# A change to a kernel

A Trainium2 kernel in raw Bass. Each change is traced through the code before it is run; then its result is given, and at the end why.

## The inputs

From the reference program:

~~~python
D_MODEL = 1024
BATCH = 1
SEQ = 256
DEPTH = 1
DEC_BATCH = 1
DEC_SEQ = 64
PAST_LEN = 256
CHUNK = 64
QBLOCK = 128
RMS_EPS = 1e-6
SSM_GROUPS = 32
SSM_GROUP_CH = 16
SSM_WIDTH = SSM_GROUPS * SSM_GROUP_CH
SSM_STATE = 64
DT_MIN = 0.001
DT_MAX = 0.1
MLA_HEADS = 8
QK_NOPE = 64
QK_ROPE = 32
QK_HEAD = QK_NOPE + QK_ROPE
V_HEAD = 64
Q_LORA = 384
KV_LORA = 256
ROPE_BASE = 10000.0
MLA_WIDTH = MLA_HEADS * V_HEAD
MEM_TOKENS = 256
MEM_HEADS = 4
MEM_HEAD = 128
MEM_WIDTH = MEM_HEADS * MEM_HEAD
N_BRANCHES = 3
IN_WIDTH = SSM_WIDTH + Q_LORA + KV_LORA + QK_ROPE + MEM_WIDTH + N_BRANCHES * D_MODEL
N_EXPERT_GROUPS = 4
EXPERTS_PER_GROUP = 8
N_EXPERTS = N_EXPERT_GROUPS * EXPERTS_PER_GROUP
TOP_K_IN_GROUP = 2
EXPERT_FF = 256
kernel_name = "hybrid_s5_mla_memxattn_hiermoe_stream_step"
~~~

The reference program's inputs, by name, type and shape:

~~~text
x_prompt: float32 [1, 256, 1024]
x_sample: float32 [1, 64, 1024]
cache_mla_ckv: float32 [1, 1, 256, 256]
cache_mla_kpe: float32 [1, 1, 256, 32]
cache_ssm_re: float32 [1, 1, 32, 64]
cache_ssm_im: float32 [1, 1, 32, 64]
cache_mem_k: float32 [1, 1, 256, 4, 128]
cache_mem_v: float32 [1, 1, 256, 4, 128]
mem_prompt: float32 [1, 256, 1024]
g_attn: float32 [1, 1024]
w_in: float32 [1, 1024, 4768]
ssm_a_re: float32 [1, 32, 64]
ssm_a_im: float32 [1, 32, 64]
ssm_log_dt: float32 [1, 32]
ssm_b_re: float32 [1, 32, 64, 16]
ssm_b_im: float32 [1, 32, 64, 16]
ssm_c_re: float32 [1, 32, 16, 64]
ssm_c_im: float32 [1, 32, 16, 64]
ssm_d: float32 [1, 512]
w_glu: float32 [1, 512, 2048]
g_qlat: float32 [1, 384]
w_uq: float32 [1, 384, 768]
g_kvlat: float32 [1, 256]
w_ukv: float32 [1, 256, 1024]
g_qn: float32 [1, 96]
g_kn: float32 [1, 96]
w_o_mla: float32 [1, 512, 1024]
g_mem: float32 [1, 1024]
w_mem_kv: float32 [1, 1024, 1024]
g_mqn: float32 [1, 128]
g_mkn: float32 [1, 128]
w_o_mem: float32 [1, 512, 1024]
w_out: float32 [1, 1024, 1024]
g_ffn: float32 [1, 1024]
w_rg: float32 [1, 1024, 4]
b_rg: float32 [1, 4]
w_re: float32 [1, 1024, 32]
b_re: float32 [1, 4, 8]
w_e1: float32 [1, 32, 1024, 256]
w_e3: float32 [1, 32, 1024, 256]
w_e2: float32 [1, 32, 256, 1024]
~~~

## The kernel

This version passes the check below. Parts that the changes do not touch are left out, as marked.

~~~python
import math
from contextlib import ExitStack
import numpy as np
import concourse.bass as bass
from concourse import mybir
F32 = mybir.dt.float32
I32 = mybir.dt.int32
ALU = mybir.AluOpType
ACT = mybir.ActivationFunctionType
AX = mybir.AxisListType
D = 1024
KD = D // 128
SEQ, DEC, PAST, MEMT = 256, 64, 256, 256
TOK = SEQ + DEC
TILES = [(0, 128), (128, 128), (256, 64)]
NT = len(TILES)
# ... lines 17 to 27 left out
NE, FF = NG * EPG, 256
B = 32
PAIRS, TEAM = NE // 2, 128 // B
TEAMS = NE // TEAM
# ... lines 32 to 36 left out
UPS, DOWNS = 7, 6
# ... lines 38 to 44 left out
def layout(parts):
    at, out = 0, {}
# ... lines 47 to 102 left out
KQ_UNITS = [("k", j, half) for j in range(5) for half in (0, 1)] + [("q", t, half) for t in range(NT) for half in (0, 1)]
# ... lines 104 to 131 left out
def middle():
# ... lines 133 to 232 left out
    put("last_y")
# ... lines 234 to 243 left out
LAST_WOUT = [("wout", 2, 0), ("wout", 2, 1), ("wout", 0, 2)]
SUMS = [(2, (0, 1)), (0, (0,)), (0, (1,)), (1, (0,)), (1, (1,))]
ADDS = sum(len(cs) for _, cs in SUMS)
# ... lines 247 to 255 stand in the diff
def emptier(unit):
    if unit[0] in ("mem", "mla"):
        return {"S": "act", "PT": "act", "O": "dve", "OT": "act"}[unit[1]]
    return "dve" if unit[0].startswith("out") else "act"
def units_in_order():
    out = [(("xT", t, g), ("dve", "act")[g]) for t in range(NT) for g in range(2)]
    out += [(("u", 0), "act"), ("par", "act")] + [(("u", m), "act") for m in range(1, 4)]
# ... lines 263 to 270 left out
UNIT_NO = {k: n for n, (k, _) in enumerate(UNITS)}
def last_use():
# ... lines 273 to 276 left out
    for g, (d0, nd) in enumerate(DGROUPS):
# ... lines 278 to 280 left out
    for g, (d0, nd) in enumerate(OGROUPS):
# ... lines 282 to 287 left out
NORM_NO = {k: n for n, k in enumerate(NORMS)}
NORM_WIDTH = {"x": D, "m": D, "ql": QL, "ck": KVL, "qm": MD, "mk": MD, "kq": QK, "f": D}
NORM_HEADS = {"x": 1, "m": 1, "ql": 1, "ck": 1, "qm": MH, "mk": MH, "kq": 4, "f": 1}
def norm_rows(key):
# ... lines 292 to 294 left out
    if kind == "kq":
        what, j, _ = KQ_UNITS[n]
        return KEYS[j][1] if what == "k" else TILES[j][1]
    return TILES[n][1]
class Steps:
    def __init__(self, eng, own):
        self.eng, self.own, self.count = eng, own, {}
    def mark(self, ins, sem=None, by=1):
        sem = self.own if sem is None else sem
        ins.then_inc(sem, by)
        self.count[sem] = self.count.get(sem, 0) + by
# ... lines 306 to 309 left out
def build(nc, a, o, scratch):
    ctx = ExitStack()
    with ctx:
# ... lines 313 to 325 left out
        (X,), _ = place(at0, ("X", [128, NT, D]))
        (cst, halves), at2 = place(at1, ("cst", [128, NCONST]), ("halves", [128, 4]))
        (sums, rstd, means), at3 = place(at2, ("sums", [128, len(NORMS), 4]), ("rstd", [128, len(NORMS), 4]), ("means", [128, len(NORMS), 4]))
        (hid, hidT, WG, tmp, rid_ov), _ = place(at2, ("hid", [128, 2, 128]), ("hidT", [128, 2, 128]), ("WG", [128, TOK]), ("tmp", [128, NT, 128]),
                                          ("rid_ov", [128, 2, NT]))
# ... lines 331 to 336 left out
        (gateB, turnt), turnt_end = place(at4, ("gateB", [128, KD, TOK]), ("turnt", [128, 2, 2, SEQ // 2]))
        (tab1, gx), gx_end = place(at3, ("tab1", [128, 2, TOK]), ("gx", [128, KD]))
        assert turnt_end <= at5 and gx_end <= at4
        (h2,), _ = place(at4, ("h2", [128, NT, D]))
        (qlat, ckv), at6 = place(at5, ("qlat", [128, NT, QL]), ("ckv", [128, 5, KVL + ROPE]))
        (gateA,), _ = place(at5, ("gateA", [128, KD, TOK]))
# ... lines 343 to 345 left out
        (yT,), _ = place(at5 + size([128, 2, D // 2]), ("yT", [128, KD, 128]))
        (yb, xg, S, Sg, xT), at_routes = place(at5, ("yb", [128, 2, D // 2]), ("xg", [128, D]), ("S", [128, NT, 128]), ("Sg", [128, NT, 128]),
# ... lines 348 to 357 left out
        (junk,), junk_end = place(at7, ("junk", [128, D], mybir.dt.bfloat16))
        (rs, ridg, ovf, ovi), routes_end = place(at_routes, ("rs", [128, 24, NT]), ("ridg", [128, 2, NT, TEAMS]), ("ovf", [1, 2, OV_TEAMS * TEAM]),
# ... lines 360 to 362 left out
        (mk, mv, qmem, mem, memT), at9 = place(at8, *memory, ("mem", [128, 2, D]), ("memT", [128, KD, MEMT]))
        at9 = at8 + 38912
        (mkT, qmT), _ = place(at8 + 22528, ("mkT", [128, 2, MH, MEMT]), ("qmT", [128, MH, TOK]))
        (ckT, qlT, V, kT), _ = place(at8, ("ckT", [128, 2, 576]), ("qlT", [128, 3, TOK]), ("V", [128, 5, 512]), ("kT", [128, H, 576]))
# ... lines 367 to 370 left out
        (trig, wB, wC, rotA, rotB, hS, tab0), at12 = place(
            at11, ("trig", [128, 2, GP, BASE]), ("wB", [128, 2, 4, 128]), ("wC", [128, 2, 4, 128]),
            ("rotA", [128, 2, TOK]), ("rotB", [128, 2, TOK]), ("hS", [128, 4, 2, TOK]), ("tab0", [128, 2, TOK]))
        tabs = (tab0, tab1)
        (finrow,), _ = place(at11, ("finrow", [GP, 4, 128]))
        (hT, oTmem, oTmla), at13 = place(at12, ("hT", [128, KD, TOK]), ("oTmem", [128, 4, TOK]), ("oTmla", [128, 4, TOK]))
        (gsmall,), _ = place(at12 + size(hT.shape) + size(oTmem.shape), ("gsmall", [128, QL + KVL + 2 * QK + 2 * MD]))
        late = max(at13, at8 + 4 * 16384 + 5 * 8192)
# ... lines 379 to 384 stand in the diff
        def crossed(t):
            return (crossed0, crossed1)[t // 2][:, t % 2, :]
        (s5raw, dtraw), _ = place(late + 10240, ("s5raw", [GP, 5, 128]), ("dtraw", [GP, 2]))
        E13, E2 = [None] * UPS, [None] * DOWNS
        at = at8
        for kind, n in (("up", 0), ("up", 1), ("down", 0), ("down", 1), ("up", 2), ("up", 3), ("down", 2), ("down", 3), ("down", 4)):
            if kind == "up":
                (E13[n],), at = place(at, (f"E13_{n}", [128, 2, KD, FF]))
            else:
                (E2[n],), at = place(at, (f"E2_{n}", [128, 2, D]))
        (E2[5], E13[4], E13[5], E13[6]), at15 = place(late, ("E2_5", [128, 2, D]), *[(f"E13_{n}", [128, 2, KD, FF]) for n in (4, 5, 6)])
        PS = ctx.enter_context(nc.psum_tensor("PS", [128, 8, 512], F32))
        BU, YB, FIRST_ROWS = 5, 7, 5
        LAST_RANKS = len(UNITS) % RING
        def const(name, rows_=128):
            x, y = CONST[name] if name in CONST else EARLY[name]
            return (cst if name in CONST else early)[0:rows_, x:y]
        ident = const("ident")
# ... lines 403 to 408 left out
        names = """x0_loaded x1_loaded x2_loaded x_again gx_loaded params_loaded ident_loaded const_loaded early_loaded warm_ready gains_loaded mem_loaded s5_loaded cache_loaded
            gffn_loaded router_loaded psum_full emptied_act emptied_dve sums_ready rstd_ready h_ready mem_ready
            s5_raw_ready s5_scaled s5_mag_ready s5_reduced s5_sin_ready s5_den s5_rden s5_padded s5_angles s5_trig turn_tables
            bu_full bu_free h_state y_full y_skipped y_square y_inner y_tanh z_ready finals_copied finals_full
            finals_out ql_ready ck_ready qm_ready mk_ready scores_max kq_ready gcol_ready gcol_loaded merged h2_ready
# ... lines 414 to 420 stand in the diff
        down_loaded = [sem(f"down_loaded{i}") for i in range(DOWNS)]
        def bank(key):
            return PS[:, UNIT_NO[key] % RING, :]
# ... lines 424 to 431 left out
        def chunk_source(name):
# ... lines 433 to 447 left out
            if name.startswith("gate"):
                c = C_GATE + D * {"A": BRANCH_A, "B": BRANCH_B, "C": BRANCH_C}[name[4]] + 128 * d0
# ... lines 450 to 453 left out
            if name.startswith("glu"):
                w = a["w_glu"][0].rearrange("(k p) n -> p k n", p=128)
                n = 128 * nd
                return [(dst[:, :, 0:n], w[:, :, 128 * d0:128 * d0 + n]),
                        (dst[:, :, n:2 * n], w[:, :, D + 128 * d0:D + 128 * d0 + n])]
# ... lines 459 to 469 left out
        def _(sp):
            st = Steps(sp, None)
            stored = []
            def store(dst, src):
                stored.append(st.mark(sp.dma_start(dst, src), s["stored"], 16))
# ... lines 475 to 500 left out
            for n, name in enumerate(("ssm_b_re", "ssm_b_im")):
# ... lines 502 to 504 left out
            for n, name in enumerate(("ssm_c_re", "ssm_c_im")):
# ... lines 506 to 510 left out
            for n, name in enumerate(("g_kn", "g_qn")):
# ... lines 512 to 523 left out
            for t in range(2):
                sp.wait_ge(s["mk_ready"], t + 1)
                sp.wait_ge(*emptied_at(UNIT_NO["mv1", t]))
                store(o["mem_k"][128 * t:128 * t + 128, :], mk[:, 0, t, :])
                store(o["mem_v"][128 * t:128 * t + 128, :], mv[:, 0, t, :])
            for n in range(CHUNK_NO["gateC0"], CHUNK_NO["uq"] + 1):
                load_chunk(n)
            for t, (f, n) in enumerate(TILES):
                sp.wait_ge(s["ck_ready"], t + 1)
                j = KEY_OF_TILE[t]
                store(o["ckv_p"][f:f + n, :] if t < 2 else o["ckv_s"], ckv[0:n, j, 0:KVL])
                store(o["kpe_p"][f:f + n, :] if t < 2 else o["kpe_s"], ckv[0:n, j, KVL:])
# ... lines 536 to 538 left out
            for t, (f, n) in enumerate(TILES):
                sp.dma_start(X[0:n, t, :], xp[f:f + n, :] if t < 2 else xs).then_inc(s["x_again"], 16)
            sp.wait_ge(s["h_state"], GP)
            sp.dma_start(grow[:], a["g_ffn"][0].partition_broadcast(128)).then_inc(s["gffn_loaded"], 16)
            sp.wait_ge(s["finals_out"], 1)
# ... lines 544 to 550 stand in the diff
                for j0, j1 in ((0, 2),) if e < NE - 1 else ((0, 1), (1, 2)):
                    sp.dma_start(E2[e % DOWNS][:, j0:j1, :], e2_src[:, e, j0:j1, :])                        .then_inc(down_loaded[e % DOWNS] if j0 == 0 else s["last_down_loaded"], 16)
            def done(key):
# ... lines 554 to 562 left out
            load_up(0)
            load_down(0)
            load_chunk(CHUNK_NO["glu1"])
            load_up(1)
            load_down(1)
            load_chunk(CHUNK_NO["glu2"])
            st.after(stored[-1])
            load_up(2)
            load_up(3)
            load_chunk(CHUNK_NO["wout0"])
            done(("outB", KD - 1))
            load_down(2)
            load_chunk(CHUNK_NO["wout1"])
            load_chunk(CHUNK_NO["wout2"])
            load_down(3)
            load_down(4)
            sp.wait_ge(s["merged"], KD)
            load_down(5)
            done(LAST_WOUT[NT - 1])
# ... lines 582 to 595 stand in the diff
                sp.wait_ge(s["y_mm"], PAIRS)
                with sp.Fori(0, OV_TEAMS) as i:
                    sp.wait_ge(s["ov_done"], i + 1)
                    for b in range(TEAM):
                        e = sp.value_load(ovi[0:1, bass.ds(TEAM * i + b, 1)], min_val=0, max_val=NE - 1)
                        for n in range(2):
                            sp.dma_start(E13[b][:, n, :, :], e13_src[n][:, bass.ds(e, 1), :, :].rearrange("p e k n -> p (e k) n"))\
# ... lines 603 to 614 stand in the diff
            mm = nc.tensor.matmul
            def begin(key):
                n = UNIT_NO[key]
# ... lines 618 to 628 left out
            def warmed(times):
                for _ in range(times):
                    mm(PS[:, YB, 0:256], wB[:, 0, 0, :], wB[:, 0, 1:3, :], start=True, stop=True)
# ... lines 632 to 634 left out
            for t, (f, n) in enumerate(TILES):
                for g in range(2):
                    pe.wait_ge(s["h_ready"], 2 * t + g + 1)
                    out = begin(("xT", t, g))
                    for k in range(4):
                        ins = nc.tensor.transpose(out[:, k * n:k * n + n], Hn[0:n, t, 4 * g + k::KD], ident[0:n, 0:n])
                    end(ins)
                    warmed(((0, 2), (0, 1), (1, 2))[t][g])
            def feature_major(key, w, cols, rhs, kt):
                out = begin(key)
                for k in range(kt):
                    ins = mm(out[:, 0:TOK], w[:, k, cols:cols + 128], rhs[:, k, :], start=(k == 0), stop=(k == kt - 1))
                end(ins)
            def token_major(key, w, c0, cols, lhs, f, n, kt, blocks=None):
                out = begin(key)
                for k in range(kt):
                    if blocks is not None:
                        pe.wait_ge(blocks, k + 1)
                    for r, part in column_parts(n, cols):
                        ins = mm(out[r:r + n, 0:part.stop - part.start], lhs[:, k, f:f + n], w[:, k, c0 + part.start:c0 + part.stop],
# ... lines 655 to 700 left out
            def s5_turn(q):
# ... lines 702 to 708 left out
                mm(PS[:, BU + 1, 0:TOK], wB[x:x + 32, 1, t, :], crossed(t)[x:x + 32], start=True, stop=True).then_inc(s["bu_full"], 1)
# ... lines 710 to 727 left out
            def attention(kind, units, step, m):
# ... lines 729 to 744 left out
                    if step == "S":
                        for x in range(nh):
                            for c in range(parts):
# ... lines 748 to 750 left out
                                else:
                                    k0 = 0 if t < 2 else 256
# ... lines 753 to 755 left out
                    elif step == "PT":
                        emptied((kind, "S", m))
                        at = 0
# ... lines 759 to 764 left out
                    else:
                        emptied((kind, "PT", m))
                        dv = MD if mem_ else VH
                        for x in range(nh):
                            for b, rows_ in enumerate(kb):
                                for c in range(parts):
                                    h = h0 + nh * c + x
                                    at = 128 * (x * len(kb) + b) + n * c
# ... lines 773 to 796 left out
            def latents_up(m):
                what, j, half = KQ_UNITS[m]
# ... lines 799 to 806 left out
            def heads_transposed(m):
                what, j, half = KQ_UNITS[m]
# ... lines 809 to 867 left out
            def first_ranks():
                pe.wait_ge(s["onehot_ready"], 1)
                pe.wait_ge(s["const_loaded"], 16)
                mm(PS[:, YB, 0:NE], const("upper"), both[:, 0, :], start=True, stop=True).then_inc(s["rank_full"], 1)
            def next_ranks():
                pe.wait_ge(s["onehot_ready"], 2)
                mm(PS[:, YB, NE:2 * NE], const("upper"), both[:, 1, :], start=True, stop=False)
                mm(PS[:, YB, NE:2 * NE], const("ones"), both[:, 0, :], start=False, stop=True).then_inc(s["rank_full"], 1)
                for t in range(NT - 1):
                    mm(PS[:, LAST_RANKS, 0:2 * NE], const("ones"), both[:, t:t + 1, :].broadcast_to([128, 2, NE]), start=(t == 0), stop=False)
            def last_ranks():
                pe.wait_ge(s["onehot_ready"], NT)
                mm(PS[:, LAST_RANKS, 0:NE], const("upper", DEC), both[0:DEC, 2, :], start=False, stop=False)
                mm(PS[:, LAST_RANKS, NE:2 * NE], const("ones", DEC), both[0:DEC, 2, :], start=False, stop=True).then_inc(s["rank_full"], 1)
# ... lines 882 to 930 left out
            def row_transposes(full):
                for k in range(KD):
                    ins = nc.tensor.transpose(PS[:, k // 4, 128 * (k % 4):128 * (k % 4) + 128], xg[:, k::KD], ident)
# ... lines 934 to 938 left out
            def weight_transposes(full):
                for t, (f, n) in enumerate(TILES):
                    ins = nc.tensor.transpose(PS[:, 7, f:f + n], Sg[0:n, t, :], ident[0:n, 0:n])
                ins.then_inc(full, 1)
            def spread(g):
                pe.wait_ge(s["gated"], g + 1)
                if g > 0:
                    pe.wait_ge(s["sum_added"], added_by(len(SUMS) * (g - 1) + 3))
                weight_transposes(s["weights_full"])
            def up(p):
                for e in (2 * p, 2 * p + 1):
                    pe.wait_ge(up_loaded[e % UPS], 32 * (e // UPS + 1))
                pe.wait_ge(s["xt_ready"], 2 * (p // 2) + 1)
                if p >= 2:
                    pe.wait_ge(s["hid_ready"], p - 1)
# ... lines 954 to 961 stand in the diff
                for n, slot in enumerate(slots):
                    for j in range(2):
                        r = 64 * n + B * j
                        ins = mm(PS[r:r + B, 2 + par, 0:FF], xT[:, k, place_ + B * n:place_ + B * n + B],
                                 E13[slot][:, :, k, 128 * j:128 * j + 128], start=(k == 0), stop=(k == KD - 1))
                return ins
            def hid_transpose(p):
                par = p % 2
# ... lines 970 to 972 left out
                nc.tensor.transpose(PS[:, 4, 0:128], hid[:, par, :], ident).then_inc(s["ht_full"], 1)
            def down(p):
                for e in (2 * p, 2 * p + 1):
                    pe.wait_ge(down_loaded[e % DOWNS], 16 * (e // DOWNS + 1))
                pe.wait_ge(s["ht_ready"], p + 1)
                if p > 0:
                    pe.wait_ge(s["y_dve"], p)
                    pe.wait_ge(s["y_act"], p)
                second = (s["last_down_loaded"], 16) if p == PAIRS - 1 else None
                down_products([(2 * p + n) % DOWNS for n in range(2)], p % 2, second).then_inc(s["y_mm"], 1)
            def down_products(slots, par, second=None):
                for j in range(2):
                    if j == 1 and second is not None:
                        pe.wait_ge(*second)
                    for c in range(2):
                        for n, slot in enumerate(slots):
                            r = 64 * c + B * n
                            ins = mm(PS[r:r + B, 5, :], hidT[:, par, 64 * n + B * j:64 * n + B * j + B],
                                     E2[slot][:, j, 512 * c:512 * c + 512], start=(j == 0), stop=(j == 1))
                return ins
            def sum_products(n):
                t, cs = SUMS[n % len(SUMS)]
                f, rows_ = TILES[t]
                for c in cs:
                    r = 64 * c if len(cs) > 1 else 0
                    ins = mm(PS[r:r + rows_, sum_bank(n), :], WG[:, f:f + rows_], yb[:, c, :], start=True, stop=True)
                return ins
            def add_team(g, ns):
                for n in ns:
                    m = len(SUMS) * g + n
                    if n == 0:
                        pe.wait_ge(s["weights_ready"], g + 1)
                        pe.wait_ge(s["y_dve"], 2 * g + 2)
# ... lines 1006 to 1020 stand in the diff
                    choose(p // 2 + 1)
                hid_transpose(p)
                if p > 0 and p % 2 == 0:
                    add_team(p // 2 - 1, range(3, len(SUMS)))
                elif p % 2 == 1 and p < PAIRS - 1:
# ... lines 1026 to 1035 stand in the diff
                    rows_done(0, s["ov_rows_full"])
                    pe.wait_ge(s["ov_rows_ready"], 2 * i + 2)
                    row_transposes(s["ov_xt_full"])
# ... lines 1039 to 1042 left out
                    for h in range(2):
# ... lines 1044 to 1047 left out
                        nc.tensor.transpose(PS[:, 4, 0:128], hid[:, h, :], ident).then_inc(s["ov_ht_full"], 1)
# ... lines 1049 to 1051 left out
                        down_products([2 * h, 2 * h + 1], h).then_inc(s["ov_y_mm"], 1)
                    pe.wait_ge(s["ov_weights_ready"], i + 1)
                    pe.wait_ge(s["ov_y_dve"], 2 * i + 2)
                    for n in range(len(SUMS)):
                        if n >= 2:
                            pe.wait_ge(s["ov_added"], ADDS * i + added_by(n - 2))
                        sum_products(n).then_inc(s["ov_sum_full"], 1)
        @block.scalar
        def _(act):
            st = Steps(act, s["act_step"])
            fn = nc.scalar.activation
# ... lines 1063 to 1066 left out
            def empty(dst, src, func=ACT.Copy, **kw):
                return st.mark(fn(dst, src, func, **kw), s["emptied_act"])
            def empty_rows(dst, src, n):
                parts = column_parts(n, dst.free_size())
                return [st.mark(fn(dst[:, part], src[r:r + n, 0:part.stop - part.start], ACT.Copy),
                                s["emptied_act"] if part.stop == dst.free_size() else None) for r, part in parts]
            def sumsq(key, srcs, *after):
                n = norm_rows(key)
                st.after(*after)
                for h, src in enumerate(srcs):
# ... lines 1077 to 1097 left out
            def s5_functions():
                act.wait_ge(s["s5_scaled"], 1)
                fn(s5tmp[:, 2, :], s5tmp[:, 0, :], ACT.Exp).then_inc(s["s5_mag_ready"], 1)
                act.wait_ge(s["s5_reduced"], 1)
                fn(s5tmp[:, 5, :], s5tmp[:, 4, :], ACT.Sin).then_inc(s["s5_sin_ready"], 1)
                fn(s5tmp[:, 6, :], s5tmp[:, 4, :], ACT.Sin, scale=0.5).then_inc(s["s5_sin_ready"], 1)
# ... lines 1104 to 1178 left out
            def query_latents(t):
                f, n = TILES[t]
                if t == 0:
                    act.wait_ge(s["stored"], 16 * 10)
# ... lines 1183 to 1186 left out
            def latents_up(m):
                what, j, half = KQ_UNITS[m]
# ... lines 1189 to 1206 left out
            def heads_transposed(m):
                what, j, half = KQ_UNITS[m]
# ... lines 1209 to 1218 left out
            def y_squared(t):
# ... lines 1220 to 1222 left out
                fn(gelu[:, t % 2, :], uT[:, t, :], ACT.Square).then_inc(s["y_square"], 1)
            def y_tanh(t):
                act.wait_ge(s["y_inner"], t + 1)
                fn(gelu[:, t % 2, :], gelu[:, t % 2, :], ACT.Tanh, scale=math.sqrt(2 / math.pi)).then_inc(s["y_tanh"], 1)
            run = {"mkT": memory_keys, "qmT": memory_queries, "qlT": query_latents, "ckT": key_latents, "kq": latents_up,
                   "kqT": heads_transposed, "s5T": s5_operand, "finals": last_states, "z0": y_squared, "z2": y_tanh}
            for kind, *which in MIDDLE:
# ... lines 1230 to 1233 left out
                elif kind.startswith("gate"):
                    if (kind, which[0]) == ("gateA", 0):
                        act.wait_ge(s["stored"], 16 * 10)
                    dst = {"A": gateA, "B": gateB, "C": mergedT}[kind[-1]]
                    empty(dst[:, which[0], :], full((kind, which[0]))[:, 0:TOK], ACT.Tanh, scale=0.5)
                elif kind in CHUNK_NO:
                    projection(kind, *which)
            for d in range(KD):
# ... lines 1242 to 1244 left out
                empty(gsig[:, d % 2, :], src[:, 0:TOK], ACT.Tanh, scale=0.5)
            for t, (f, n) in enumerate(TILES):
                act.wait_ge(*emptied_at(UNIT_NO[LAST_WOUT[t]]))
                sumsq(("f", t), [X[0:n, t, :]])
# ... lines 1249 to 1251 left out
            fn(ex4[:, 1], ex4[:, 0], ACT.Exp).then_inc(s["logits_exp"], 1)
            act.wait_ge(s["logits_in"], 2)
            fn(rs[:, 5, :], rs[:, 4, :], ACT.Exp).then_inc(s["logits_exp"], 1)
            def copies(g, full, dst, ready, *after, banks=0):
                for h in range(2):
# ... lines 1257 to 1259 left out
                    fn(dst[:, 512 * h:512 * h + 512], PS[:, banks + h, :], ACT.Copy).then_inc(ready, 1)
            xT_flat = xT[:].rearrange("p k n -> p (k n)")
            def row_copies(g):
                copies(g, s["rows_full"], xg, s["rows_ready"], *([(s["xt_full"], 2 * g)] if g > 0 else []),
                       banks=0 if g > 0 else FIRST_ROWS)
            def x_copies(g):
                copies(g, s["xt_full"], xT_flat, s["xt_ready"], *([(s["ab_full"], 2 * g)] if g > 0 else []))
            def weight_copy(g):
                act.wait_ge(s["weights_full"], g + 1)
# ... lines 1269 to 1274 stand in the diff
                if p >= 2:
                    act.wait_ge(s["ht_full"], p - 1)
                fn(hid[:, par, :], PS[:, 2 + par, 0:128], ACT.Tanh, scale=0.5).then_inc(s["tanh_ready"], 1)
            def y_copy(p):
# ... lines 1279 to 1285 stand in the diff
                gate(p)
                if p % 2 == 0:
                    weight_copy(p // 2)
                elif p < PAIRS - 1:
                    row_copies(p // 2 + 1)
# ... lines 1291 to 1296 stand in the diff
                    act.wait_ge(s["ov_rows_full"], 2 * i + 2)
                    for h in range(2):
                        fn(xg[:, 512 * h:512 * h + 512], PS[:, h, :], ACT.Copy).then_inc(s["ov_rows_ready"], 1)
                    act.wait_ge(s["ov_xt_full"], 2 * i + 2)
                    for h in range(2):
                        fn(xT_flat[:, 512 * h:512 * h + 512], PS[:, h, :], ACT.Copy).then_inc(s["ov_xt_ready"], 1)
                    act.wait_ge(s["ov_weights_full"], i + 1)
                    fn(WG[:], PS[:, 7, 0:TOK], ACT.Copy).then_inc(s["ov_weights_ready"], 1)
                    for h in range(2):
                        act.wait_ge(s["ov_ab"], 2 * i + h + 1)
                        fn(hid[:, h, :], PS[:, 2 + h, 0:128], ACT.Tanh, scale=0.5).then_inc(s["ov_tanh"], 1)
        @block.vector
        def _(dve):
            st = Steps(dve, s["dve_step"])
# ... lines 1311 to 1321 left out
            def scaled_heads(rows_, key, heads, gain, ready):
                n = norm_rows(key)
                r = norm(key)
                for h in range(heads):
                    ins = V_.scalar_tensor_tensor(rows_[:, h, :], rows_[:, h, :], r[:, h:h + 1], gain[0:n], ALU.mult, ALU.mult)
# ... lines 1327 to 1330 left out
            def x_rows(t, g):
                n = TILES[t][1]
                dst, src = (x[0:n, t, :].rearrange("p (i k) -> p i k", k=KD)[:, :, 4 * g:4 * g + 4] for x in (Hn, X0))
                V_.tensor_scalar(dst, src, norm(("x", t)), None, ALU.mult).then_inc(s["h_ready"], 1)
            def x_copy(t):
                f, n = TILES[t]
                src = full(("xT", t, 0))[:, 0:4 * n].rearrange("p (k n) -> p k n", k=4)
                st.mark(V_.tensor_tensor(hT[:, 0:4, f:f + n], src, gx[:, 0:4, None].broadcast_to([128, 4, n]), ALU.mult), s["emptied_dve"])
            for n, x in enumerate((0.625, -0.375)):
# ... lines 1340 to 1361 left out
            while n < BASE:
# ... lines 1363 to 1365 left out
                c0, s0 = cosT[:, :, 0:n], sinT[:, :, 0:n]
# ... lines 1367 to 1428 left out
            def attention(kind, units, step, m):
# ... lines 1430 to 1437 left out
                if step == "S":
                    src = full((kind, "S", m))[:, 0:nh * nk]
                    heads = src.rearrange("p (h k) -> p h k", h=nh)
                    if kind == "mla" and t < 2:
                        mask = const(f"mask{t}")[0:n, None, :].broadcast_to([n, nh, nk])
                        link(V_.scalar_tensor_tensor(heads, heads, SCALE_MLA, mask, ALU.mult, ALU.add))
                        V_.tensor_reduce(w[:, 0, 0:nh], heads, AX.X, ALU.max, negate=True).then_inc(s["scores_max"], 1)
# ... lines 1445 to 1475 left out
            def heads_up(m):
                what, j, half = KQ_UNITS[m]
# ... lines 1478 to 1670 left out
            st.mark(V_.tensor_tensor(ridg[:], wide(home, TEAMS), const("teams")[:, None, None, :].broadcast_to([128, 2, NT, TEAMS]),
# ... lines 1672 to 1675 left out
            st.mark(V_.tensor_reduce(nb, ncmp[:], AX.X, ALU.add))
            link(V_.tensor_reduce(j2, jcmp[:], AX.X, ALU.add))
# ... lines 1678 to 1686 left out
            link(V_.scalar_tensor_tensor(rid, ex2, float(B), rank2, ALU.mult, ALU.add))
            link(V_.tensor_tensor(ovcmp[:], incl[0:1, None, :].broadcast_to([1, NOV, NE]),
                                  const("iota")[0:1, 0:NOV, None].broadcast_to([1, NOV, NE]), ALU.is_le))
            link(V_.tensor_reduce(ovf[:, 0, 0:NOV], ovcmp[:], AX.X, ALU.add))
# ... lines 1691 to 1695 left out
            link(V_.tensor_reduce(first, filled, AX.X, ALU.add))
            V_.tensor_copy(ovi[:, OV_TEAMS * TEAM:], first).then_inc(s["ov_ready"], 1)
            st.mark(V_.tensor_scalar(rid_ov[:], rid, float(NE * B), None, ALU.subtract))
            dve.sem_inc(s["ov_done"], 1)
            def hidden(p):
                dve.wait_ge(s["tanh_ready"], p + 1)
                hidden_products(p % 2, s["dve_moe"], p, s["hid_ready"])
            def hidden_products(par, half, n, ready):
                h, ab = hid[:, par, :], PS[:, 2 + par, :]
                V_.scalar_tensor_tensor(h, h, 1.0, ab[:, 0:128], ALU.add, ALU.mult).then_inc(half, 1)
                dve.wait_ge(half, n + 1)
                V_.tensor_tensor(h, h, ab[:, 128:256], ALU.mult).then_inc(ready, 1)
            def hid_copy(p):
                par = p % 2
                dve.wait_ge(s["ht_full"], p + 1)
                if p >= 2:
                    dve.wait_ge(s["y_mm"], p - 1)
                V_.tensor_copy(hidT[:, par, :], PS[:, 4, 0:128]).then_inc(s["ht_ready"], 1)
            def y_copy(p):
# ... lines 1715 to 1721 stand in the diff
                dve.wait_ge(s["gated"], g)
                x = ridg[:, :, :, g:g + 1]
                choose(x, range(NT))
                weigh(x)
            def sums_of(n):
                t, cs = SUMS[n % len(SUMS)]
                rows_ = TILES[t][1]
                for c in cs:
                    r = 64 * c if len(cs) > 1 else 0
                    x = X[0:rows_, t, 512 * c:512 * c + 512]
                    yield V_.tensor_tensor(x, x, PS[r:r + rows_, sum_bank(n), :], ALU.add)
            def add_team(g, ns):
                for n in ns:
                    m = len(SUMS) * g + n
                    dve.wait_ge(s["sum_full"], m + 1)
                    for ins in sums_of(m):
                        ins.then_inc(s["sum_added"], 1)
            for p in range(PAIRS):
                if p % 2 == 1 and p < PAIRS - 1:
                    next_team(p // 2 + 1)
                hidden(p)
                if p > 0 and p % 2 == 0:
                    add_team(p // 2 - 1, range(3))
                hid_copy(p)
                if p > 0 and p % 2 == 0:
                    add_team(p // 2 - 1, range(3, len(SUMS)))
# ... lines 1748 to 1756 stand in the diff
                    for t in range(NT):
                        first_places(t, x).then_inc(s["ov_step"], 1)
                    dve.wait_ge(s["ov_step"], OV_STEPS * i + 3)
                    for t in range(NT):
                        all_places(t, x).then_inc(s["ov_chosen"], 1)
                    for k in range(2):
                        for t in range(NT):
                            gated_places(k, t, x).then_inc(s["ov_step"], 1)
                    dve.wait_ge(s["ov_step"], OV_STEPS * i + 9)
                    all_gated().then_inc(s["ov_gated"], 1)
                    V_.tensor_scalar(rid_ov[:], rid_ov[:], 128.0, None, ALU.subtract).then_inc(s["ov_step"], 1)
                    for h in range(2):
                        dve.wait_ge(s["ov_tanh"], 2 * i + h + 1)
                        hidden_products(h, s["ov_half"], 2 * i + h, s["ov_hid"])
                        dve.wait_ge(s["ov_ht_full"], 2 * i + h + 1)
                        V_.tensor_copy(hidT[:, h, :], PS[:, 4, 0:128]).then_inc(s["ov_ht_ready"], 1)
                        dve.wait_ge(s["ov_y_mm"], 2 * i + h + 1)
                        V_.tensor_copy(yb[64 * h:64 * h + 64, 0, :], PS[0:64, 5, :]).then_inc(s["ov_step"], 1)
                        V_.tensor_copy(yb[64 * h:64 * h + 64, 1, :], PS[64:128, 5, :]).then_inc(s["ov_y_dve"], 1)
                    dve.wait_ge(s["ov_step"], OV_STEPS * i + OV_STEPS)
                    dve.wait_ge(s["ov_y_dve"], 2 * i + 2)
                    for n in range(len(SUMS)):
                        dve.wait_ge(s["ov_sum_full"], len(SUMS) * i + n + 1)
                        for ins in sums_of(n):
                            ins.then_inc(s["ov_added"], 1)
                    dve.wait_ge(s["ov_added"], ADDS * i + ADDS)
                    dve.sem_inc(s["ov_done"], 1)
        @block.gpsimd
        def _(pool):
            st = Steps(pool, s["pool_step"])
# ... lines 1787 to 1789 left out
            def norms(first, last):
                for n in range(first, last):
                    key = NORMS[n]
                    rows_, heads = norm_rows(key), NORM_HEADS[key[0]]
                    pool.wait_ge(s["sums_ready"], n + 1)
                    link(g_.tensor_scalar(means[0:rows_, n, 0:heads], sums[0:rows_, n, 0:heads], 1.0 / NORM_WIDTH[key[0]], EPS, ALU.mult, ALU.add))
                    g_.tensor_tensor(rstd[0:rows_, n, 0:heads], means[0:rows_, n, 0:heads], halves[0:rows_, 0:heads], ALU.pow)\
# ... lines 1797 to 1801 left out
            pool.wait_ge(*emptied_at(UNIT_NO["par"]))
# ... lines 1803 to 1809 left out
            c1 = 6.28125
# ... lines 1811 to 1853 left out
            def turn_tables(q):
# ... lines 1855 to 1867 left out
                g_.tensor_copy(T[:, :, SEQ:TOK], T[:, :, 0:DEC]).then_inc(s["turn_tables"], 1)
# ... lines 1869 to 1902 left out
~~~

## The check

Each version is built for the chip and then run in the instruction-level simulator with its race detector on. The run must end, and the outputs must be finite and agree with the reference within bounds. A version can fail by a data race, a semaphore race, a deadlock, NaN or inf, wrong values, a read of memory that it has not written, or a refusal by the build. The simulator fills memory that was never written with NaN and refuses most reads of bytes that still belong to an earlier tile. The race detector takes semaphore waits and drains, with what follows from them, as order. Queue order serves between TensorE's matmuls and transposes, except in the row-tile case below; on another engine it does not order a compute instruction's write after an earlier compute instruction's read, whatever the distance. It also counts as data races, when nothing orders them, two engines on one PSUM bank and 32-partition quadrant, reads included; two matmuls from different row tiles of one tiling mode into one bank and quadrant; and two Pool instructions in which different Q7 cores both read or both write the same 16 partitions, the cores being counted from each operand's start partition. A wait on an engine's compute instruction covers its earlier compute instructions. Most reads of SBUF or PSUM bytes last written under another tensor's name are refused, padding included.

## Change 1, to the kernel above

~~~diff
--- before.py
+++ after.py
@@ -247,9 +247,11 @@
 OV_STEPS = 3 + 6 + 1 + 2
 def added_by(n):
     return ADDS * (n // len(SUMS)) + sum(len(cs) for _, cs in SUMS[:n % len(SUMS) + 1])
-LAST_SUMS = len(SUMS) * (TEAMS - 1)
 def sum_bank(m):
-    return (6, 7, 0, 1, 2)[m - LAST_SUMS] if m >= LAST_SUMS else 6 + m % len(SUMS) % 2
+    return 6 + m % len(SUMS) % 2
+LAST_TILES = (2, 0, 1)
+LAST_BANKS = {(2, 0): (6, 0), (2, 1): (6, 64), (0, 0): (7, 0), (0, 1): (0, 0), (1, 0): (1, 0), (1, 1): (2, 0)}
+LAST_K = 6
 MIDDLE = middle()
 NOT_UNITS = ("turn_in", "turn_scan", "turn_back", "norm_qm", "norm_mk", "norm_kq", "norm_ql", "norm_ck",
              "z0", "z1", "z2", "z3", "last_y", "finals")
@@ -379,6 +381,7 @@
         (uT, gelu, mtmp, mergedT, *W), at14 = place(late, ("uT", [128, 4, TOK]), ("gelu", [128, 2, TOK]), ("mtmp", [128, 2, TOK]),
                                                     ("mergedT", [128, KD, TOK]), *[(f"W{i}", [128, WSLOT]) for i in range(WSLOTS)])
         gsig = gelu
+        last_rows, last_weights = xg[:, 0:512], xg[0:64, 512:512 + TOK]
         (crossed0,), crossed_end = place(at4 + size(bbar.shape) + size(btmp.shape), ("crossed0", [128, 2, TOK]))
         (crossed1,), _ = place(late + size(uT.shape) + size(gelu.shape), ("crossed1", [128, 2, TOK]))
         assert crossed_end <= at4 + 10240
@@ -414,7 +417,7 @@
             router_ready logits_in logits_exp onehot_ready rank_full chosen ov_ready gated rows_full rows_ready weights_full weights_ready xt_full xt_ready
             ab_full tanh_ready hid_ready ht_full ht_ready y_mm y_dve y_act sum_full sum_added
             ov_w ov_chosen ov_gated ov_rows_full ov_rows_ready ov_weights_full ov_weights_ready ov_xt_full ov_xt_ready ov_ab ov_tanh ov_hid ov_ht_full ov_ht_ready ov_y_mm ov_y_dve ov_sum_full
-            ov_added ov_step ov_done stored pe_passed act_step dve_step pool_step dve_moe ov_half last_up_loaded last_down_loaded""".split()
+            ov_added ov_step ov_done stored pe_passed act_step dve_step pool_step dve_moe ov_half last_up_loaded last_down_loaded weights_moved last_y last_full last_act last_dve""".split()
         s = {n: sem(n) for n in names}
         chunk_loaded = [sem(f"chunk_loaded{i}") for i in range(WSLOTS)]
         up_loaded = [sem(f"up_loaded{i}") for i in range(UPS)]
@@ -544,7 +547,7 @@
             for n, name in enumerate(("sre_p", "sim_p", "sre_s", "sim_s")):
                 store(o[name], finrow[:, n, :])
             def load_up(e):
-                for k0, k1 in ((0, KD),) if e < NE - 1 else ((0, KD // 2), (KD // 2, KD)):
+                for k0, k1 in ((0, KD),) if e < NE - 1 else ((0, LAST_K), (LAST_K, KD)):
                     for n in range(2):
                         sp.dma_start(E13[e % UPS][:, n, k0:k1, :], e13_src[n][:, e, k0:k1, :])                            .then_inc(up_loaded[e % UPS] if k0 == 0 else s["last_up_loaded"], 16)
             def load_down(e):
@@ -582,14 +585,18 @@
             for e in range(4, UPS):
                 load_up(e)
             for p in range(PAIRS):
-                if 2 * p + UPS < NE:
+                ups, downs = (range(2 * p + n, min(2 * p + 2 + n, NE)) for n in (UPS, DOWNS))
+                if ups:
                     sp.wait_ge(s["ab_full"], p + 1)
-                    for e in range(2 * p, min(2 * p + 2, NE - UPS)):
-                        load_up(e + UPS)
-                if 2 * p + DOWNS < NE:
+                for e in ups:
+                    if e != NE - 2:
+                        load_up(e)
+                if downs:
                     sp.wait_ge(s["y_mm"], p + 1)
-                    for e in range(2 * p, min(2 * p + 2, NE - DOWNS)):
-                        load_down(e + DOWNS)
+                for e in downs:
+                    load_down(e)
+                if NE - 2 in ups:
+                    load_up(NE - 2)
             sp.wait_ge(s["ov_ready"], 2)
             teams = sp.value_load(ovi[0:1, OV_TEAMS * TEAM:], min_val=0, max_val=OV_TEAMS)
             with sp.If(teams > 0):
@@ -603,12 +610,12 @@
                                 .then_inc(s["ov_w"], 16)
                         sp.dma_start(E2[b][:], e2_src[:, bass.ds(e, 1), :, :].rearrange("p e k n -> p (e k) n")).then_inc(s["ov_w"], 16)
                 sp.wait_ge(s["ov_done"], OV_TEAMS + 1)
-            for n, (t, cs) in enumerate(SUMS):
+            for i, t in enumerate(LAST_TILES):
                 f, rows_ = TILES[t]
-                sp.wait_ge(s["sum_added"], added_by(len(SUMS) * (TEAMS - 1) + n))
                 dst = o["y_p"][f:f + rows_, :] if t < 2 else o["y_s"]
-                c0, c1 = 512 * cs[0], 512 * cs[-1] + 512
-                store(dst[:, c0:c1], X[0:rows_, t, c0:c1])
+                for c, by in enumerate(("last_act", "last_dve")):
+                    sp.wait_ge(s[by], i + 1)
+                    store(dst[:, 512 * c:512 * c + 512], X[0:rows_, t, 512 * c:512 * c + 512])
             st.after(stored[-1])
         @block.tensor
         def _(pe):
@@ -954,8 +961,8 @@
                 for k in range(KD):
                     if k == 4:
                         pe.wait_ge(s["xt_ready"], 2 * (p // 2) + 2)
-                        if p == PAIRS - 1:
-                            pe.wait_ge(s["last_up_loaded"], 32)
+                    if (p, k) == (PAIRS - 1, LAST_K):
+                        pe.wait_ge(s["last_up_loaded"], 32)
                     ins = up_products(k, [(2 * p + n) % UPS for n in range(2)], 64 * (p % 2), p % 2)
                 ins.then_inc(s["ab_full"], 1)
             def up_products(k, slots, place_, par):
@@ -1006,15 +1013,42 @@
                         pe.wait_ge(s["y_act"], 2 * g + 2)
                         if g > 0:
                             pe.wait_ge(s["sum_added"], ADDS * g)
-                    if n >= 2 and m < LAST_SUMS:
+                    if n >= 2:
                         pe.wait_ge(s["sum_added"], added_by(m - 2))
                     sum_products(m).then_inc(s["sum_full"], 1)
+            def last_place(t, c):
+                bank_, r = LAST_BANKS[t, c]
+                return PS[r:r + TILES[t][1], bank_, :]
+            def rows_so_far():
+                pe.wait_ge(s["sum_added"], ADDS * (TEAMS - 1))
+                pe.wait_ge(s["weights_ready"], TEAMS)
+                for t in LAST_TILES:
+                    n = TILES[t][1]
+                    mm(last_place(t, 0), ident[0:n, 0:n], X[0:n, t, 0:512], start=True, stop=False)
+            def add_last_but_one(t, c):
+                f, n = TILES[t]
+                mm(last_place(t, c), WG[0:64, f:f + n], yb[0:64, c, :], start=(c == 1), stop=False)
+            def add_last():
+                pe.wait_ge(s["weights_moved"], 1)
+                pe.wait_ge(s["last_y"], 2)
+                for t in LAST_TILES:
+                    f, n = TILES[t]
+                    for c, weights in enumerate((last_weights[:, f:f + n], WG[64:128, f:f + n])):
+                        mm(last_place(t, c), weights, last_rows[64 * c:64 * c + 64, :], start=False, stop=True).then_inc(s["last_full"], 1)
             x_transposes(0)
             for p in range(PAIRS):
                 if p == PAIRS - 1:
                     pe.wait_ge(s["ov_ready"], 2)
                     teams = pe.value_load(ovi[0:1, OV_TEAMS * TEAM:], min_val=0, max_val=OV_TEAMS)
+                    rows_so_far()
+                    pe.wait_ge(s["y_dve"], PAIRS - 1)
+                    pe.wait_ge(s["y_act"], PAIRS - 1)
+                    for t in LAST_TILES[0:2]:
+                        for c in range(2):
+                            add_last_but_one(t, c)
                 up(p)
+                if p == PAIRS - 1:
+                    add_last_but_one(LAST_TILES[2], 0)
                 if p > 0 and p % 2 == 0:
                     add_team(p // 2 - 1, range(3))
                 elif p % 2 == 1 and p < PAIRS - 1:
@@ -1026,10 +1060,13 @@
                     x_transposes(p // 2 + 1)
                 if p % 2 == 0:
                     spread(p // 2)
+                if p == PAIRS - 1:
+                    add_last_but_one(LAST_TILES[2], 1)
                 down(p)
-            add_team(TEAMS - 1, range(len(SUMS)))
+            add_last()
             with pe.If(teams > 0):
-                pe.wait_ge(s["sum_added"], ADDS * TEAMS)
+                pe.wait_ge(s["last_act"], NT)
+                pe.wait_ge(s["last_dve"], NT)
                 with pe.Fori(0, OV_TEAMS) as i:
                     pe.wait_ge(s["ov_chosen"], NT * i + NT)
                     pe.sem_inc(s["pe_passed"], 1)
@@ -1269,6 +1306,8 @@
                 if g > 0:
                     act.wait_ge(s["sum_full"], len(SUMS) * g)
                 fn(WG[:], PS[:, 7, 0:TOK], ACT.Copy).then_inc(s["weights_ready"], 1)
+                if g == TEAMS - 1:
+                    fn(last_weights, PS[64:128, 7, 0:TOK], ACT.Copy).then_inc(s["weights_moved"], 1)
             def gate(p):
                 par = p % 2
                 act.wait_ge(s["ab_full"], p + 1)
@@ -1279,7 +1318,10 @@
                 act.wait_ge(s["y_mm"], p + 1)
                 if p >= 2 and p % 2 == 0:
                     act.wait_ge(s["sum_full"], len(SUMS) * (p // 2))
-                fn(yb[64 * (p % 2):64 * (p % 2) + 64, 1, :], PS[64:128, 5, :], ACT.Copy).then_inc(s["y_act"], 1)
+                if p == PAIRS - 1:
+                    fn(last_rows[:, 256:512], PS[:, 5, 256:512], ACT.Copy).then_inc(s["last_y"], 1)
+                else:
+                    fn(yb[64 * (p % 2):64 * (p % 2) + 64, 1, :], PS[64:128, 5, :], ACT.Copy).then_inc(s["y_act"], 1)
             row_copies(0)
             x_copies(0)
             for p in range(PAIRS):
@@ -1291,6 +1333,11 @@
                     x_copies(p // 2 + 1)
                 y_copy(p)
             act.wait_ge(s["ov_ready"], 2)
+            for i, t in enumerate(LAST_TILES):
+                bank_, r = LAST_BANKS[t, 0]
+                n = TILES[t][1]
+                act.wait_ge(s["last_full"], 2 * i + 2)
+                fn(X[0:n, t, 0:512], PS[r:r + n, bank_, :], ACT.Copy).then_inc(s["last_act"], 1)
             teams = act.value_load(ovi[0:1, OV_TEAMS * TEAM:], min_val=0, max_val=OV_TEAMS)
             with act.If(teams > 0):
                 with act.Fori(0, OV_TEAMS) as i:
@@ -1715,7 +1762,10 @@
                 dve.wait_ge(s["y_mm"], p + 1)
                 if p >= 2 and p % 2 == 0:
                     dve.wait_ge(s["sum_full"], len(SUMS) * (p // 2))
-                V_.tensor_copy(yb[64 * (p % 2):64 * (p % 2) + 64, 0, :], PS[0:64, 5, :]).then_inc(s["y_dve"], 1)
+                if p == PAIRS - 1:
+                    V_.tensor_copy(last_rows[:, 0:256], PS[:, 5, 0:256]).then_inc(s["last_y"], 1)
+                else:
+                    V_.tensor_copy(yb[64 * (p % 2):64 * (p % 2) + 64, 0, :], PS[0:64, 5, :]).then_inc(s["y_dve"], 1)
             def next_team(g):
                 dve.wait_ge(s["rows_full"], 2 * g)
                 dve.wait_ge(s["weights_full"], g)
@@ -1748,9 +1798,14 @@
                 y_copy(p)
             dve.wait_ge(s["ov_ready"], 2)
             teams = dve.value_load(ovi[0:1, OV_TEAMS * TEAM:], min_val=0, max_val=OV_TEAMS)
-            add_team(TEAMS - 1, range(len(SUMS)))
+            for i, t in enumerate(LAST_TILES):
+                bank_, r = LAST_BANKS[t, 1]
+                n = TILES[t][1]
+                dve.wait_ge(s["last_full"], 2 * i + 2)
+                V_.tensor_tensor(X[0:n, t, 512:D], X[0:n, t, 512:D], PS[r:r + n, bank_, :], ALU.add).then_inc(s["last_dve"], 1)
             with dve.If(teams > 0):
-                dve.wait_ge(s["sum_added"], ADDS * TEAMS)
+                dve.wait_ge(s["last_act"], NT)
+                dve.wait_ge(s["last_dve"], NT)
                 with dve.Fori(0, OV_TEAMS) as i:
                     dve.wait_ge(s["ov_done"], i + 1)
                     x = rid_ov[:, :, :, None]
~~~

### Trace

1. Hunks in order.
 - `sum_bank` is now always 6/7. `LAST_TILES`, `LAST_BANKS` (banks 6, 7, 0, 1, 2) and `LAST_K = 6` are new.
 - `last_rows = xg[:, 0:512]` and `last_weights = xg[0:64, 512:832]` are views of `xg`.
 - New semaphores: `weights_moved`, `last_y`, `last_full`, `last_act`, `last_dve`.
 - SP: the split of expert 31 moves to k=6, the load loop is rewritten, and the final stores wait on `last_act`/`last_dve`.
 - PE: the `last_up_loaded` wait moves to k=6. `rows_so_far`, `add_last_but_one` and `add_last` replace `add_team(7)`, and the overflow wait changes.
 - ACT: second copy out of bank 7, `y_copy(15)` into `last_rows`, three final copies into X.
 - DVE: `y_copy(15)` into `last_rows`, three final adds, and the overflow wait changes.

2. Constants. NE=32, TEAM=4, TEAMS=8, PAIRS=16, ADDS=2+1+1+1+1=6. For team 6, n=0..4 use banks 6, 7, 6, 7, 6. Removing `m < LAST_SUMS` matters only for team 7, which no longer reaches `add_team`.

3. SP loads.
 - p=0: ups 7, 8 after `ab_full` 1 and downs 6, 7 after `y_mm` 1. Slots 0, 1 are free in both rings.
 - p=11: ups are 29, 30. 29 goes at once, then downs 28, 29 after `y_mm` 12, then 30 into slot 2, last used by expert 23 in pair 11. `ab_full` 12 covers it.
 - p=12: ups is 31, slot 3, last used by expert 24 in pair 12, and `ab_full` 13 covers it; downs are 30, 31.
 - p=13: both ranges are empty.
 - Does anything before `y_mm` 12 need expert 30? It is used only in pair 15, so no cycle forms.
 - Expert 31's first part is k 0..5 on `up_loaded`, and the rest is k 6..7, 32 increments on `last_up_loaded`. The PE wait at k=6 matches.

4. Who held `xg` before `last_weights`? ACT writes it in `weight_copy(7)` at p=14. The last readers are the row transposes of team 7, issued by PE at p=13. ACT's `x_copies(7)` at p=13 waits for `xt_full`, counted after those transposes, before p=14 begins. The reads are finished. The columns 512:832 and 0:512 are disjoint.

5. `rows_so_far` at p=15, PE. It waits `sum_added` >= 42 and `weights_ready` >= 8. Teams 0..6 give 7*6=42, and PE issued the team-6 sums during p=14, so the count is reachable. Bank 6 is free once the adds of team 6 are done. Banks 0 and 1 last served `x_transposes(7)`; `up(14)` already waited `xt_ready` 15 and 16, so ACT has emptied them.

6. Bank 7 in the same function. For t=0, `mm(last_place(t, 0), ident..., start=True)` writes `PS[0:128, 7, :]`. ACT reads bank 7 twice: `fn(WG[:], PS[:, 7, 0:TOK]...).then_inc(s["weights_ready"], 1)`, then `fn(last_weights, PS[64:128, 7, 0:TOK]...).then_inc(s["weights_moved"], 1)`. Is the second read ordered before the matmul?
 - `weights_ready` 8 belongs to the first copy, and it covers earlier ACT instructions, not the later one.
 - `weights_moved` is waited only in `add_last`, after `down(15)`.
 - `y_act` >= 15, which would cover the second copy through `y_copy(14)`, is waited after `rows_so_far()`. `down(14)` waited only `y_act` >= 14, from `y_copy(13)`, earlier than `weight_copy(7)`.
 - `sum_added` 42 comes from DVE, whose waits up to there (`tanh_ready`, `sum_full` and `ht_full` among them) need nothing ACT does after the first copy; `ov_ready` is earlier still.
 So nothing orders the PE write against the ACT read in bank 7, partitions 64..127. It is the same memory as well as the same bank: the matmul could overwrite weights still being moved. This is a data race.

7. `y_copy(15)`, bank 5. Before, DVE read `PS[0:64, 5, :]` and ACT `PS[64:128, 5, :]`, in different quadrants. Now DVE does `V_.tensor_copy(last_rows[:, 0:256], PS[:, 5, 0:256])` and ACT `fn(last_rows[:, 256:512], PS[:, 5, 256:512], ...)`. Both read all four quadrants of bank 5. Does anything separate them? Each waits `y_mm` >= 16, and for p=15 the `sum_full` branch is skipped because p is odd. Between that wait and the copy neither waits for the other; both only increment `last_y`. The Trainium skill's PSUM page says that two engines on one bank and 32-partition quadrant collide, a ScalarE read with a VectorE read and disjoint columns included. The split by columns therefore conflicts in all four quadrants, and both copies are released by the same increment. This too counts as a data race.

8. Bank 2 for (1,1). `up(14)` wrote it. Are its readers done? PE's `hid_transpose(14)` precedes `rows_so_far`, and its opening lines are left out. Another path suffices: `down(14)` waits `ht_ready` 15, from DVE's `hid_copy(14)`, which follows `hidden(14)`; that in turn waited `tanh_ready` 15. Both readers are covered. `up(15)` uses bank 3.

9. Accumulation flags. (2,0) starts on bank 6 partitions 0..63 and (2,1) on 64..127, so the zero regions are separate quadrants. (0,0), (1,0), (0,1) and (1,1) each own a bank. Column half 1 starts in `add_last_but_one` with `start=(c == 1)`, half 0 in `rows_so_far`. No clear hits another group.

10. Row tiles. `add_last_but_one` contracts partitions 0..63; the c=1 product of `add_last` contracts 64..127 into the same bank. Between them PE waits `last_y` 2, reached only after `y_mm` 16, which covers the earlier matmuls. Within `add_last`, c=0 and c=1 differ in bank or, for tile 2, in quadrant. Operand starts match: `last_weights` with `last_rows[0:64]`, and `WG[64:128]` with `last_rows[64:128]`.

11. Ends. `last_full` reaches 2, 4, 6 against waits `2 * i + 2`. ACT writes X[.., 0:512] after the identity matmuls, which `last_full` covers, and DVE touches 512:1024. In tile 2, ACT reads bank 6 partitions 0..63 and DVE 64..127. The other pairs use different banks. The stores wait on both counts. No deadlock appears, and ACT and DVE are each the only source of their own count.

12. Weighing. Steps 6 and 7 are both unordered on every schedule. Step 6 is first in program order, the bank-7 matmul against the move of the weights. Step 7 follows at pair 15 with two engines released together on bank 5. Wrong values could follow either, but the race detector should report first. The forecast is a data race.

Verdict before the run: it fails with a data race (chance of passing: 3 in 100).

### Result

The version failed with a data race.

~~~text
PsumBankConflict: PSUM bank conflict (core 0): PE WRITE(PS) and the earlier Activation READ(PS) both use PSUM bank 7, partitions 64-95, and nothing orders them: the earlier instruction is Activation instruction #407 and engine PE is only synchronized with Activation instructions through #406.
Prior Instruction I-4373 : ACT Activation out=[dt.float32@xg_84_set+512:[[1024, 64], [1, 320]]] in=[dt.float32@PS_set+265728:[[4096, 64], [1, 320]], 0, 1, 0] func=ActivationFunctionType.Copy  update:S[weights_moved]++1
Current Instruction I-3271 :  PE Matmult out=[dt.float32@PS_set+3584:[[4096, 128], [1, 512]]] in=[dt.float32@X_51_set:[[3072, 128], [1, 512]], dt.float32@cst_52_set:[[529, 128], [1, 128]]] start_tensor_calc=True stop_tensor_calc=False tile_size=(128, 128) tile_position=(0, 0) 
~~~

## Trying a fix

Step 6 found it: I-3271, a `rows_so_far` matmul, writes bank 7 while I-4373, ACT #407 (`weights_moved`), may still read it; PE is ordered only through #406. That function must wait for `weights_moved`. Step 7's bank 5 clash needs the quadrant split back.

~~~diff
--- before.py
+++ after.py
@@ -1023,4 +1023,5 @@
                 pe.wait_ge(s["sum_added"], ADDS * (TEAMS - 1))
                 pe.wait_ge(s["weights_ready"], TEAMS)
+                pe.wait_ge(s["weights_moved"], 1)
                 for t in LAST_TILES:
                     n = TILES[t][1]
@@ -1320,5 +1321,5 @@
                     act.wait_ge(s["sum_full"], len(SUMS) * (p // 2))
                 if p == PAIRS - 1:
-                    fn(last_rows[:, 256:512], PS[:, 5, 256:512], ACT.Copy).then_inc(s["last_y"], 1)
+                    fn(last_rows[64:128, :], PS[64:128, 5, :], ACT.Copy).then_inc(s["last_y"], 1)
                 else:
                     fn(yb[64 * (p % 2):64 * (p % 2) + 64, 1, :], PS[64:128, 5, :], ACT.Copy).then_inc(s["y_act"], 1)
@@ -1764,5 +1765,5 @@
                     dve.wait_ge(s["sum_full"], len(SUMS) * (p // 2))
                 if p == PAIRS - 1:
-                    V_.tensor_copy(last_rows[:, 0:256], PS[:, 5, 0:256]).then_inc(s["last_y"], 1)
+                    V_.tensor_copy(last_rows[0:64, :], PS[0:64, 5, :]).then_inc(s["last_y"], 1)
                 else:
                     V_.tensor_copy(yb[64 * (p % 2):64 * (p % 2) + 64, 0, :], PS[0:64, 5, :]).then_inc(s["y_dve"], 1)
~~~

The wait puts both ACT reads of bank 7 before the identity matmuls, and ACT raises `weights_moved` at pair 14 without needing pair 15, so no cycle forms. Splitting bank 5 at partition 64 fills the same bytes of `last_rows` from separate quadrants, and `last_y` still reaches 2. The remaining risk is a hidden fault among left-out lines or in the row tiles of the last sums; a pass is likely. Chance of passing: 87 in 100.

The patched version passed the check.

The pass confirms that the patched version is free of the reported race; it was not run on a chip. The patch cures both faults, though no run tested the bank 5 hunks alone. "needs the quadrant split back" is too strong: a wait between the two copies would also order them. So is "must wait for `weights_moved`": the wait for `y_act` 15, moved ahead of `rows_so_far()`, would cover the second copy as well. Given up are the split by columns and some overlap: the new wait holds back tile 2 in bank 6 too, and could stand before tile 0.

## Why change 1 failed

The PSUM page of the Trainium skill supplies the rule: two engines in one bank and quadrant at once collide. The matmul would also overwrite weights not yet moved, so a chip would be harmed where the two overlap; whether they do is not run.

Before the change, `weight_copy` read bank 7 once, and `add_team` waited for that copy's `weights_ready` before its sums. Bank 5 was emptied by quadrant.

The trace in hindsight. The forecast was right, and step 6 decided it: it ruled out `weights_ready` 8, `y_act` 14 in `down(14)`, and DVE's `sum_added` 42 as order.

Step 7's second fault, the bank 5 reads split by columns, never reached a message. The patched version no longer has it, since each engine reads its own quadrants; that it alone would fail is likely, not run. The pass settles for the simulator the doubts about loads, row tiles and the final counts in steps 3, 10 and 11, whose lines the patch leaves alone. Steps 4 and 5 lean partly on left-out lines of the row transposes and `copies`.

To carry over. When a second copy out of a PSUM bank is added behind one that already signals, check that the next access to that bank and quadrant by another engine is ordered after the second copy, for example by its own semaphore or by that of a later compute instruction of the same engine. When two engines share the emptying of a bank, split it by quadrant, or order the two reads; a split by columns alone does not keep them apart.
